# A change to a kernel

A Trainium2 kernel in raw Bass for eight cores. Each change is traced through the code before it is run; then its result is given, and at the end why.

## The inputs

From the reference program:

~~~python
D_MODEL = 1024
BATCH = 8
SEQ = 2048
DEPTH = 1
DEC_BATCH = 16
DEC_SEQ = 16
PAST_LEN = 4096
CHUNK = 64
WINDOW = 128
WIN_CHUNKS = WINDOW // CHUNK
N_HEADS = 16
N_KV_HEADS = 4
HEAD_DIM = 64
GROUP_REP = N_HEADS // N_KV_HEADS
ATTN_WIDTH = N_HEADS * HEAD_DIM
KV_WIDTH = N_KV_HEADS * HEAD_DIM
POOL_WINDOWS = (2, 4, 8, 16)
N_POOL_GROUPS = len(POOL_WINDOWS)
POOL_WIDTH = D_MODEL
POOL_GROUP = POOL_WIDTH // N_POOL_GROUPS
POOL_HIST = max(POOL_WINDOWS) - 1
N_BUCKETS = 32
MAX_DISTANCE = 128
EPS = 1e-6
NEG_INF = -1e30
SPLIT_SIZES = (ATTN_WIDTH, KV_WIDTH, KV_WIDTH, ATTN_WIDTH, POOL_WIDTH, POOL_WIDTH, D_MODEL, D_MODEL)
IN_WIDTH = sum(SPLIT_SIZES)
def setup_inputs(seed: int = 0) -> dict:
    key = jax.random.key(seed)
    ks = jax.random.split(key, 16)
    def nrm(k, shape, scale):
        return jax.random.normal(k, shape, jnp.float32) * scale
    return {
        "x_prompt": nrm(ks[0], (BATCH, SEQ, D_MODEL), 1.0),
        "x_sample": nrm(ks[1], (DEC_BATCH, DEC_SEQ, D_MODEL), 1.0),
        "state_attn_k": nrm(ks[2], (DEPTH, DEC_BATCH, WINDOW, N_KV_HEADS, HEAD_DIM), 1.0),
        "state_attn_v": nrm(ks[3], (DEPTH, DEC_BATCH, WINDOW, N_KV_HEADS, HEAD_DIM), 1.0),
        "state_pool": nrm(ks[4], (DEPTH, DEC_BATCH, POOL_HIST, POOL_WIDTH), 1.0),
        "norm_gain": 1.0 + nrm(ks[5], (DEPTH, D_MODEL), 0.1),
        "w_in": nrm(ks[6], (DEPTH, D_MODEL, IN_WIDTH), D_MODEL ** -0.5),
        "q_norm_gain": 1.0 + nrm(ks[7], (DEPTH, HEAD_DIM), 0.1),
        "k_norm_gain": 1.0 + nrm(ks[8], (DEPTH, HEAD_DIM), 0.1),
        "attn_sinks": nrm(ks[9], (DEPTH, N_HEADS), 1.0),
        "rel_bias": nrm(ks[10], (N_BUCKETS, N_HEADS), 0.5),
        "pool_w": nrm(ks[11], (DEPTH, N_POOL_GROUPS, POOL_GROUP, POOL_GROUP), POOL_GROUP ** -0.5),
        "pool_scale": 1.0 + nrm(ks[12], (DEPTH, POOL_WIDTH), 0.1),
        "w_attn_br": nrm(ks[13], (DEPTH, ATTN_WIDTH, D_MODEL), ATTN_WIDTH ** -0.5),
        "w_pool_br": nrm(ks[14], (DEPTH, POOL_WIDTH, D_MODEL), POOL_WIDTH ** -0.5),
        "w_out": nrm(ks[15], (DEPTH, D_MODEL, D_MODEL), D_MODEL ** -0.5),
    }
~~~

## The kernel

This version passes the check below. Parts that the changes do not touch are left out, as marked.

~~~python
from contextlib import ExitStack
import math
import numpy as np
import concourse.bass as bass
import concourse.mybir as mybir
from concourse.bass_utils import run_bass_kernel_spmd
F32 = mybir.dt.float32
BF16 = mybir.dt.bfloat16
ALU = mybir.AluOpType
AF = mybir.ActivationFunctionType
NCORES = 8
SEQ = 2048
D = 1024
NT = SEQ // 128
NTOK = SEQ + 32
NCH = 5
# ... lines 17 to 31 stand in the diff
    return slice(t * 128, min((t + 1) * 128, NTOK))
class Banks:
    def __init__(self):
        self.n = [0] * 8
        self.i = 0
    def rot(self, lo, n):
        self.i += 1
        return self.use(lo + self.i % n)
    def use(self, b):
        self.n[b] += 1
        return (b, self.n[b])
def plan():
    bk = Banks()
    out = []
# ... lines 46 to 94 stand in the diff
        for c in range(NCH):
            gate("pg", i, c)
    def pool_parts(lo, n):
        its = [(lo + k, GORDER[(lo + k) // NCH], (lo + k) % NCH) for k in range(n)]
# ... lines 99 to 116 left out
        return kind in ("pu", "pool")
# ... lines 118 to 120 left out
    for kind, a in pool_parts(0, NG_GATES * NCH):
# ... lines 122 to 161 left out
    first = list(pool_parts(NG_GATES * NCH, (4 - NG_GATES) * NCH))
# ... lines 163 to 206 left out
    for c in range(EARLY, NCH):
        final(c)
    return out
def build_program():
    nc = bass.Bass("TRN2", target_bir_lowering=False, dynamic_dma_scratch_size=2048)
    def din(name, shape):
# ... lines 213 to 231 stand in the diff
    svn = dout("svn", [2, 16, 256])
    sko = dout("sko", [2, 112, 256])
    svo = dout("svo", [2, 112, 256])
    po = dout("po", [128, 8, 3, 15])
    scr = nc.dram_tensor("scr", [16, 128 * 384], F32, kind="Internal").ap()
    steps = plan()
    with ExitStack() as es:
        def sb(name, shape, dt):
            return es.enter_context(nc.sbuf_tensor(name, shape, dt))
        def sem(name):
            return es.enter_context(nc.semaphore(name))
        hT = sb("hT", [128, 8, NTOK], BF16)
        qm = sb("qm", [128, 8, NTOK], BF16)
        ga = sb("ga", [128, 8, NTOK], BF16)
# ... lines 246 to 261 stand in the diff
        arena = sb("arena", [128, AT + PL], F32)
        off = [0]
        def carve(n_f32):
# ... lines 265 to 267 left out
        kT = carve(2080).bitcast(BF16).rearrange("p (b n) -> p b n", b=2)
# ... lines 269 to 277 left out
        U = carve(2784).rearrange("p (i j c) -> p i j c", i=3, j=2)
# ... lines 279 to 284 left out
        xr1 = [arena[:, AT + 4992:AT + 4992 + CH], pwf[:, 0:CH], pwf[:, CH:2 * CH], xrx[:, 0, :], xrx[:, 1, :]]
        xr = arena[:, 0:6 * 4 * CH].rearrange("p (i j c) -> p i j c", i=6, j=4)
        mo = 6 * 4 * CH
# ... lines 288 to 315 stand in the diff
        y1_sent = [sem("y1_sent%d" % i) for i in range(5)]
        pw_in = sem("pw_in")
# ... lines 318 to 332 stand in the diff
        vo_done = sem("vo_done")
        kv_sent = sem("kv_sent")
        s_sent = sem("s_sent")
# ... lines 336 to 357 left out
        at = {}
        for kind, a, banks, blocks in steps:
            at[(kind,) + a] = banks
        def full(key, i=-1):
            b, u = at[key][i]
            return filled[b], u
        def gone(key, i=-1):
            b, u = at[key][i]
            return emptied[b], u
        order, final_step = [], {}
        for si, (kind, a, banks, blocks) in enumerate(steps):
            for blk in blocks:
                if blk not in final_step:
                    order.append(blk)
                final_step[blk] = si
        number = {blk: i for i, blk in enumerate(order)}
# ... lines 374 to 380 stand in the diff
        last_pool = [("pool",) + a for kind, a, banks, blocks in steps if kind == "pool"][-1]
        sums_at, n_sums = {}, 0
        for kind, a, banks, blocks in steps:
            if kind == "pre":
# ... lines 385 to 387 left out
        for kind, a, banks, blocks in steps:
# ... lines 389 to 393 left out
        def item_shape(t, sq):
            return (t * 128, 128) if t < NT else (SEQ + 16 * sq, 16)
        def key_tile(t, sq, kb, kt, hf):
            h = slice(hf * 64, (hf + 1) * 64)
            g = slice((2 * kb + hf) * 64, (2 * kb + hf + 1) * 64)
            if t < NT:
                s = t - 1 + kt
                return kT[h, kb, s * 128:(s + 1) * 128], vv[:, s, g], 128
# ... lines 402 to 430 stand in the diff
                    e.dma_start(out=hist, in_=hist_in).then_inc(hist_sem, 16)
                    e.wait_ge(s_sent, 16)
                    for i, (c0, hh) in enumerate(((255, 0), (255, 1), (127, 0), (127, 1))):
# ... lines 434 to 438 left out
                    e.wait_ge(kf_done, 2)
                    e.dma_start(out=kn, in_=kf).then_inc(kv_sent, 16)
                    e.wait_ge(vo_done, 3)
                    e.dma_start(out=pv, in_=vo[:, 0, :]).then_inc(kv_sent, 16)
                    for bq in range(2):
                        e.dma_start(out=svn[bq], in_=vo[0:16, 1 + bq, :]).then_inc(kv_sent, 16)
                elif kind == "early":
# ... lines 446 to 448 left out
                    e.wait_ge(*full(last_pool))
# ... lines 450 to 460 left out
                elif kind == "fin":
                    c, jb = a
                    i = 2 * c + jb // 4
                    dst = yT[i, :, (jb % 4) * CH:(jb % 4 + 1) * CH]
                    e.wait_ge(*gone(("fin", c, jb)))
                    if c < EARLY:
                        n = early_fins.index(a)
                        e.dma_start(out=dst, in_=xr1[n % 5]).then_inc(y1_sent[n % 5], 16)
# ... lines 469 to 471 left out
                    else:
                        e.dma_start(out=dst, in_=xr[:, i - 4, jb % 4, :]).then_inc(y_sent, 16)
# ... lines 474 to 478 left out
            e.wait_ge(o_state, 16 * 4)
        @block.gpsimd
        def _(e):
# ... lines 482 to 495 stand in the diff
            e.dma_start(out=kTst, in_=skT).then_inc(st_in, 16)
            e.dma_start(out=vst, in_=sv.rearrange("s t c -> t s c")).then_inc(st_in, 16)
            ns = 0
            n_m = 0
            for si, (kind, a, banks, blocks) in enumerate(steps):
                for i in loads_at.get(si, ()):
# ... lines 502 to 508 stand in the diff
                    Ui, A, B = U[:, it % 3, :, :], A_, B_
                    if it == 0:
                        e.wait_ge(inv_in, 16)
                        e.wait_ge(hist_sem, 16)
                    e.wait_ge(*gone(("pu", it, g, 0, c)))
                    e.wait_ge(*gone(("pu", it, g, 1, c)))
                    if c == NCH - 1:
                        e.tensor_copy(out=Ui[:, :, 400:464].rearrange("p j (s x) -> p j s x", s=2)[:, :, :, 0:16], in_=hist[:, b0:b0 + 2, :, :]).then_inc(tail_in, 1)
                        e.wait_ge(tail_in, it // NCH + 1)
# ... lines 518 to 527 left out
                    if w >= 4:
                        e.tensor_tensor(out=B[:, :, 4:L], in0=A[:, :, 4:L], in1=A[:, :, 2:L - 2], op=ALU.add).then_inc(sums, 1)
# ... lines 530 to 534 left out
                    if w >= 16:
                        e.wait_ge(sums, ns)
                        e.tensor_tensor(out=B[:, :, 16:L], in0=A[:, :, 16:L], in1=A[:, :, 8:L - 8], op=ALU.add).then_inc(sums, 1)
                        ns += 1
                    if c == 0:
                        F = A if g in (0, 2) else B
                        e.wait_ge(sums, ns)
                        e.tensor_tensor(out=F[:, :, 16:32], in0=F[:, :, 16:32], in1=invc[:, b0:b0 + 2, :], op=ALU.mult).then_inc(sums, 1)
                        ns += 1
                elif kind == "br1" and a[2] == 1:
                    jb, c, _ = a
                    e.wait_ge(*gone(("br1",) + a))
                    e.tensor_tensor(out=mT[:, jb, cols(c)], in0=tt[:, n_m % 2, 0, :], in1=tt[:, n_m % 2, 1, :], op=ALU.add).then_inc(mTd, 1)
                    n_m += 1
                elif kind == "br":
                    jb, c = a
                    e.wait_ge(*gone(("br", jb, c)))
                    e.tensor_tensor(out=mT[:, jb, cols(c)], in0=tt[:, n_m % 2, 0, :], in1=tt[:, n_m % 2, 1, :], op=ALU.add).then_inc(mTd, 1)
                    n_m += 1
# ... lines 554 to 575 stand in the diff
                    e.activation(out=S_sb, in_=pb[b][0:16, 0:384], func=AF.Copy).then_inc(emptied[b], 1)
                    e.wait_ge(par_in, 16)
                    e.activation(out=esink[:, 0, :], in_=sink_t, func=AF.Exp).then_inc(esink_done, 1)
                elif kind == "qa":
                    b, u = banks[0]
# ... lines 581 to 603 stand in the diff
                        e.wait_ge(parts, 7)
                    dst = (ga if typ == "ag" else gp)[:, i, cols(c)]
                    e.activation(out=dst, in_=pb[b][:, 0:CH], func=AF.Silu).then_inc(emptied[b], 1)
                elif kind == "bias":
                    for i, (ab, hh) in enumerate(((0, 0), (0, 1), (1, 0), (1, 1))):
                        e.wait_ge(toe, 16 * 4)
                        e.activation(out=E[:, ab, hh * 8:(hh + 1) * 8, :].rearrange("p h q -> p (h q)"), in_=est[:, i, :], func=AF.Exp).then_inc(e_exp, 1)
                elif kind == "sc":
                    t, sq, kb, kt = a
# ... lines 613 to 620 left out
                    e.activation(out=praw[0:nk, n % 2, :, 0:4 * nq], in_=pb01[0:nk, :, 0:4 * nq], func=AF.Exp, scale=0.125).then_inc(sc_gone, 1)
                elif kind == "norm":
                    t, sq, kb = a
# ... lines 624 to 655 left out
                elif kind == "gm1":
                    jb, c, w = a
                    b, u = banks[0]
                    if jb == 0 and c == 0 and w == 0:
# ... lines 660 to 662 left out
                        e.wait_ge(*full(last_pool))
                    if jb:
                        e.wait_ge(th_done, jb)
                    e.wait_ge(filled[b], u)
                    e.activation(out=z1[:, 2 * c + w, :], in_=pb[b][:, 0:CH], func=AF.Exp, scale=-1.0).then_inc(emptied[b], 1)
                elif kind == "gm":
# ... lines 669 to 671 left out
                    for w in range(2):
                        b, u = banks[w]
                        e.wait_ge(filled[b], u)
                        if n_m >= 2:
                            e.wait_ge(*gone(("br",) + merges[2 * 8 + n_m - 2], w))
                        e.activation(out=th[:, n_m % 2, w, :], in_=pb[b][:, 0:CH], func=AF.Tanh, scale=0.5).then_inc(emptied[b], 1)
                    n_m += 1
        @block.vector
# ... lines 680 to 701 stand in the diff
                    b, u = banks[0]
                    e.wait_ge(filled[b], u)
                    if t >= NT - 1:
                        e.tensor_copy(out=vo[0:n, n_vo, :], in_=pb[b][0:n, 0:256]).then_inc(vo_done, 1)
# ... lines 706 to 722 stand in the diff
                    e.tensor_copy(out=eparts[:, 0, :], in_=esink[:, 0, :]).then_inc(parts, 1)
                    e.wait_ge(parts, 1)
                    e.tensor_tensor(out=esink[:, 1, :], in0=esink[:, 0, :], in1=eparts[:, 0, :], op=ALU.subtract).then_inc(parts, 1)
                    e.wait_ge(parts, 2)
                    e.tensor_copy(out=eparts[:, 1, :], in_=esink[:, 1, :]).then_inc(parts, 1)
                    e.wait_ge(parts, 3)
                    e.tensor_tensor(out=esink[:, 2, :], in0=esink[:, 1, :], in1=eparts[:, 1, :], op=ALU.subtract).then_inc(parts, 1)
                    e.wait_ge(parts, 4)
                    e.tensor_scalar_mul(out=esink[:, 3, :], in0=eparts[:, 0, :], scalar1=emask[:, 0:1]).then_inc(parts, 1)
                    e.wait_ge(parts, 5)
                    e.scalar_tensor_tensor(out=esink[:, 4, :], in0=eparts[:, 1, :], scalar=emask[:, 1:2], in1=esink[:, 3, :], op0=ALU.mult, op1=ALU.add).then_inc(parts, 1)
                    e.wait_ge(parts, 6)
                    e.scalar_tensor_tensor(out=esr[:, :, :, :].rearrange("p b f r -> p (b f r)"), in0=esink[:, 2, :], scalar=emask[:, 2:3], in1=esink[:, 4, :], op0=ALU.mult, op1=ALU.add).then_inc(parts, 1)
# ... lines 736 to 740 left out
                elif kind == "sc":
                    t, sq, kb, kt = a
# ... lines 743 to 751 left out
                elif kind == "norm":
                    t, sq, kb = a
# ... lines 754 to 776 left out
                elif kind == "mix":
                    it, g, c = a
                    w = 2 << g
                    F = A_ if g in (0, 2) else B_
# ... lines 781 to 785 left out
                    ins = e.scalar_tensor_tensor(out=mixed[:, it % 2, :, 0:n], in0=F[:, :, 16:16 + n], scalar=1.0 / w, in1=U[:, it % 3, :, 16:16 + n], op0=ALU.mult, op1=ALU.subtract)
                    if c == NCH - 1:
                        for j in range(2):
                            ins = e.scalar_tensor_tensor(out=mixed[:, it % 2, j, 384:416].rearrange("p (s x) -> p s x", s=2),
# ... lines 790 to 792 left out
                elif kind == "pool":
                    it, g, c = a
                    for ob in range(2):
                        b, u = banks[ob]
                        blk = 2 * g + ob
# ... lines 798 to 809 left out
                elif kind == "br":
                    jb, c = a
                    for w in range(2):
# ... lines 813 to 817 left out
                        e.scalar_tensor_tensor(out=tt[:, n_m % 2, w, :], in0=th[:, n_m % 2, w, :], scalar=1.0, in1=pb[b][:, 0:CH], op0=ALU.add, op1=ALU.mult).then_inc(emptied[b], 1)
                    n_m += 1
                elif kind == "fin":
                    c, jb = a
                    b, u = banks[0]
                    e.wait_ge(filled[b], u)
# ... lines 824 to 831 left out
                    e.scalar_tensor_tensor(out=xs_, in0=pb[b][:, 0:CH], scalar=1.0 if c < EARLY else 0.5, in1=xs_, op0=ALU.mult, op1=ALU.add).then_inc(emptied[b], 1)
        @block.tensor
        def _(e):
            ready = set()
            def weights(blocks):
                for blk in blocks:
# ... lines 838 to 899 stand in the diff
                        wv = ring[:, number[("v", kc // 4, 0)] % RING, (kc % 4) * 256:(kc % 4 + 1) * 256]
                        ins = e.matmul(pb[b][0:n, 0:256], lhsT=hT[:, kc, t0:t0 + n], rhs=wv, start=(kc == 0), stop=(kc == 7))
                    ins.then_inc(filled[b], 1)
# ... lines 903 to 908 stand in the diff
                    q0, nq = item_shape(t, sq)
                    if t == 0 and kb == 0:
                        e.wait_ge(*gone(("qa",) + units[-1]))
                        e.wait_ge(*gone(("v", NT, 1)))
                    if t == NT:
                        e.wait_ge(st_in, 32)
                    n = n_score[a]
                    if n == 1:
                        for b, u in banks:
                            e.wait_ge(emptied[b], u)
                    else:
                        e.wait_ge(sc_gone, n - 1)
                    for hf in range(2):
                        kk, v_, nk = key_tile(t, sq, kb, kt, hf)
                        ins = e.matmul(pb[hf][0:nk, 0:4 * nq].rearrange("p (r q) -> p r q", r=4), lhsT=kk,
                                       rhs=qm[hf * 64:(hf + 1) * 64, kb * 4:(kb + 1) * 4, q0:q0 + nq], start=True, stop=True)
                    ins.then_inc(sc_full, 1)
                elif kind == "pv":
                    t, sq, kb = a
                    q0, nq = item_shape(t, sq)
                    W = 4 * nq
# ... lines 930 to 940 left out
                    for kt in kts:
                        n = n_score[a + (kt,)]
                        e.wait_ge(pt_full, n)
                        first, last = kt == kts[0], kt == kts[-1]
                        nk = key_tile(t, sq, kb, kt, 0)[2]
                        for hf in range(2):
                            kk, v_, nk = key_tile(t, sq, kb, kt, hf)
                            ins = e.matmul(pb[bo][hf * 64:(hf + 1) * 64, 0:W], lhsT=v_, rhs=pt[0:nk, n % 4, hf, 0:W], start=first, stop=last)
                        if last:
                            ins.then_inc(filled[bo], 1)
                        for hf in range(2):
                            ins = e.matmul(pb[bd][hf * 64:(hf + 1) * 64, 0:W], lhsT=ones_bf[0:nk, :], rhs=pt[0:nk, n % 4, hf, 0:W], start=False, stop=last)
# ... lines 953 to 958 left out
                elif kind == "pool":
# ... lines 960 to 964 left out
                    for ob in range(2):
# ... lines 966 to 968 left out
                        for kc in range(2):
                            ins = e.matmul(pb[b][:, 0:CH], lhsT=wb[:, g % 2, kc, ob * 128:(ob + 1) * 128], rhs=mixed[:, it % 2, kc, :], start=(kc == 0), stop=(kc == 1))
# ... lines 971 to 1026 left out
    for i, (typ, j) in enumerate(STORED):
        nat = np.arange(128) + 128 * j
        if typ in start:
# ... lines 1030 to 1045 left out
def kernel(x_prompt, x_sample, state_attn_k, state_attn_v, state_pool, norm_gain, w_in,
           q_norm_gain, k_norm_gain, attn_sinks, rel_bias, pool_w, pool_scale,
           w_attn_br, w_pool_br, w_out):
    f = lambda a: np.ascontiguousarray(np.asarray(a, dtype=np.float32))
    if "nc" not in _CACHE:
# ... lines 1051 to 1060 stand in the diff
        inv[:, blk, :] = w * (np.float32(1.0) / np.minimum(w, np.arange(16) + 1).astype(np.float32))
    par = np.zeros((128, 37), np.float32)
    par[:, 0] = np.tile(f(q_norm_gain)[0], 2)
# ... lines 1064 to 1072 stand in the diff
    x_prompt = f(x_prompt)
    x_sample = f(x_sample)
    sk_ = f(state_attn_k)[0].reshape(16, 128, 256)
    sv_ = f(state_attn_v)[0].reshape(16, 128, 256)
    spl_ = f(state_pool)[0]
    in_maps = []
# ... lines 1079 to 1085 stand in the diff
        m["skr"] = np.ascontiguousarray(sk2[:, 16:])
        m["sv"] = np.ascontiguousarray(sv_[2 * c:2 * c + 2])
        h = np.zeros((128, 8, 2, 16), np.float32)
        h[:, :, :, 1:] = spl_[2 * c:2 * c + 2].reshape(2, 15, 8, 128).transpose(3, 2, 0, 1)
# ... lines 1090 to 1096 left out
    ks = [r[c]["kn"].transpose(2, 1, 0).reshape(160, 4, 64) for c in range(NCORES)]
# ... lines 1098 to 1106 left out
~~~

## The check

Each version is built for the chip and then run in the instruction-level simulator with its race detector on. The run must end, and the outputs must be finite and agree with the reference within bounds. A version can fail by a data race, a semaphore race, a deadlock, NaN or inf, wrong values, a read of memory that it has not written, or a refusal by the build. The simulator fills memory that was never written with NaN and refuses most reads of bytes that still belong to an earlier tile. The race detector takes semaphore waits and drains, with what follows from them, as order. Queue order serves between TensorE's matmuls and transposes, except in the row-tile case below; on another engine it does not order a compute instruction's write after an earlier compute instruction's read, whatever the distance. It also counts as data races, when nothing orders them, two engines on one PSUM bank and 32-partition quadrant, reads included; two matmuls from different row tiles of one tiling mode into one bank and quadrant; and two Pool instructions in which different Q7 cores both read or both write the same 16 partitions, the cores being counted from each operand's start partition. A wait on an engine's compute instruction covers its earlier compute instructions. Most reads of SBUF or PSUM bytes last written under another tensor's name are refused, padding included.

## Change 1, to the kernel above

~~~diff
--- before.py
+++ after.py
@@ -17,15 +17,19 @@
 CH = NTOK // NCH
 EPS = 1e-6
 RING = 8
-XS = 8
 GORDER = (3, 2, 1, 0)
 NG_GATES = 3
 EARLY = 2
 EARLY_TILES = (EARLY * CH + 127) // 128
-NEW_TILES = [[t for t in range(NT + 1) if (c * CH + 127) // 128 <= t < (c * CH + CH + 127) // 128] for c in range(NCH)]
+TILES = [[t for t in range(NT + 1) if c * CH < min(t * 128 + 128, NTOK) <= c * CH + CH] for c in range(NCH)]
 STORED = [(typ, i) for typ, n in (("k", 2), ("v", 2), ("q", 8), ("ag", 8), ("pu", 8), ("pg", 8), ("ma", 8), ("mp", 8),
                                   ("wa", 8), ("wp", 8), ("wo", 8), ("pw", 2)) for i in range(n)]
 NBLK = len(STORED)
+SQUARES = ((1, 0, 0, 0), (1, 1, 0, 1), (2, 0, 1, 0), (2, 1, 1, 1), (3, 0, 1, 5), (3, 1, 2, 0), (4, 0, 2, 4), (4, 1, 2, 5))
+MEANS = ((0, 4), (1, 3), (2, 2), (3, 1))
+NORMS = {(0, 4): range(0, 3), (0, 5): range(3, 8), (1, 4): range(0, 4), (1, 5): range(4, 8),
+         (2, 3): range(0, 3), (2, 4): range(3, 6), (2, 5): range(6, 8),
+         (3, 2): range(0, 2), (3, 3): range(2, 4), (3, 4): range(4, 6), (3, 5): range(6, 8)}
 def cols(c):
     return slice(c * CH, (c + 1) * CH)
 def tile_cols(t):
@@ -46,49 +50,44 @@
     def step(kind, *a, banks=(), blocks=()):
         out.append((kind, a, list(banks), list(blocks)))
     waiting = []
-    nt = [0]
     def unit(typ, i, c):
         step("qa", typ, i, c, banks=[bk.rot(0, 5)], blocks=[(typ, i, 0)])
-        flush()
         waiting.append((typ, i, c))
-    def flush():
-        while waiting:
-            step("qb", *waiting.pop(), banks=[bk.use(5)])
-    def turn():
-        nt[0] += 1
-        return bk.use(6 + nt[0] % 2)
-    def xb(t):
-        step("xb", t, banks=[turn()])
+        if len(waiting) == 3:
+            step("qb", waiting.pop(0), waiting.pop(0))
     def values(t):
         for sq in range(1 if t < NT else 2):
-            step("v", t, sq, banks=[turn()], blocks=[("v", 0, 0), ("v", 1, 0)])
-    step("gain", banks=[bk.use(0), bk.use(1)])
-    step("xa", 0)
-    for t in NEW_TILES[0]:
-        if t < 3:
-            step("xa", t + 1)
-        xb(t)
-        if t < 3:
-            values(t)
+            step("v", t, sq, banks=[bk.use(7)], blocks=[("v", 0, 0), ("v", 1, 0)])
+    def mean(c):
+        step("ms", c, banks=[bk.use(7)])
+    def norms(c, ks):
+        for k in ks:
+            step("ht", c, k)
+    for p in range(4):
+        step("sq", 0, p)
+    mean(0)
+    norms(0, range(8))
     for c in range(NCH):
-        nxt = NEW_TILES[c + 1] if c + 1 < NCH else []
-        old = NEW_TILES[c][3:] if c == 0 else NEW_TILES[c]
         for n, (typ, i) in enumerate([("k", 0), ("k", 1), ("q", 0), ("q", 1), ("q", 2), ("q", 3)]):
             unit(typ, i, c)
-            for t in nxt[n:n + 1]:
-                step("xa", t)
-            for t in old[n:n + 1]:
+            for cs, p, cw, nw in SQUARES:
+                if (cw, nw) == (c, n):
+                    step("sq", cs, p)
+                    if p == 1:
+                        step("tree", cs)
+            if (c, n) in MEANS:
+                mean(c + 1)
+            for t in TILES[c][n - 2 + (c == 0) * -1 + (c == 4):][:1] if n - 2 - (c == 0) + (c == 4) >= 0 else []:
                 values(t)
-            if n >= 2:
-                for t in nxt[n - 2:n - 1]:
-                    xb(t)
-        if c == 0:
-            step("setup", banks=[bk.use(5)])
+            if (c, n) in NORMS:
+                norms(c + 1, NORMS[c, n])
+        if c == 1:
+            step("setup", banks=[bk.use(7)])
     step("toeplitz")
     for i in range(4, 8):
         for c in range(NCH):
             unit("q", i, c)
-    flush()
+    step("qb", waiting.pop(0), waiting.pop(0))
     def gate(typ, i, c):
         step("gate", typ, i, c, banks=[bk.rot(0, 8)], blocks=[(typ, i, 0)])
     for i in range(8):
@@ -213,19 +212,17 @@
         return nc.dram_tensor(name, shape, F32, kind="ExternalInput").ap()
     def dout(name, shape):
         return nc.dram_tensor(name, shape, F32, kind="ExternalOutput").ap()
-    x = din("x", [NTOK, D])
     xT = din("xT", [10, 128, 4 * CH])
     wts = din("wts", [NBLK, 128, 1024])
     skT = din("skT", [128, 2, 2, 128])
     skr = din("skr", [2, 112, 256])
     sv = din("sv", [2, 128, 256])
     hist_in = din("hist_in", [128, 8, 2, 16])
-    ng = din("ng", [1, D])
     par = din("par", [128, 37])
     cINV = din("cINV", [128, 128])
     rb = din("rb", [32, 16])
     cG = din("cG", [32, 384])
-    cM = din("cM", [128, 256])
+    cM = din("cM", [128, 128])
     yT = dout("yT", [10, 128, 4 * CH])
     kn = dout("kn", [128, 2, 160])
     pv = dout("pv", [128, 256])
@@ -246,16 +243,14 @@
         gp = sb("gp", [128, 8, NTOK], BF16)
         ring = sb("ring", [128, RING, 1024], BF16)
         pw_sb = sb("pw_sb", [128, 2, 1024], BF16)
-        cm = sb("cm", [128, 256], BF16)
+        bd_bf = sb("bd_bf", [128, 128], BF16)
         ones_bf = sb("ones_bf", [128, 64], BF16)
         pars = sb("pars", [128, 37], F32)
         invc = sb("invc", [128, 8, 16], F32)
         esr = sb("esr", [128, 2, 2, 4], BF16)
         xrx = sb("xrx", [128, 2, CH], F32)
-        st = sb("st", [128, NT + 1, 4], F32)
         pout = sb("pout", [128, 8, 3, 15], F32)
-        ident, bd_bf = cm[:, 0:128], cm[:, 128:256]
-        qgcol, kgcol, psc8, sink_t, emask = pars[:, 0:1], pars[:, 1:2], pars[:, 10:18], pars[:, 18:34], pars[:, 34:37]
+        qgcol, kgcol, gain8, psc8, sink_t, emask = pars[:, 0:1], pars[:, 1:2], pars[:, 2:10], pars[:, 10:18], pars[:, 18:34], pars[:, 34:37]
         mT = qm
         AT = 2080 + 2304 + 2048 + 256 + 256 + 256 + 2048 + 1024 + 1024
         PL = 832 + 3 * 928 + 2 * 928
@@ -288,28 +283,28 @@
         th = arena[:, mo:mo + 2 * CH].bitcast(BF16).rearrange("p (i w c) -> p i w c", i=2, w=2)
         gpf = gp[:, :, :].rearrange("p b n -> p (b n)").bitcast(F32)
         gaf = ga[:, :, :].rearrange("p b n -> p (b n)").bitcast(F32)
-        xbuf = gpf[:, 0:XS * 1024].rearrange("p (i c) -> p i c", i=XS)
-        hp = gaf[:, 0:2048].bitcast(BF16).rearrange("p (i c) -> p i c", i=4)
-        junk = gaf[:, 2048:2560].bitcast(BF16)
-        gain_bc = gaf[:, 2560:3584]
-        sqr = gaf[:, 3584:4416].bitcast(BF16).rearrange("p (i c) -> p i c", i=4)
-        rst = gaf[:, 4416:4416 + 4 * CH].rearrange("p (i c) -> p i c", i=4)
-        kf = gaf[:, 6080:6400].rearrange("p (b c) -> p b c", b=2)
-        vo = gaf[:, 6400:7168].rearrange("p (i c) -> p i c", i=3)
-        S_sb = gaf[0:16, 7168:7552]
-        G_sb = gaf[0:32, 7552:7936]
-        tb = gaf[0:32, 7936:7952]
-        ones_f = gaf[0:1, 7952:8080]
-        esink = gaf[:, 8080:8160].rearrange("p (i c) -> p i c", i=5)
-        eparts = gaf[:, 8160:8176].bitcast(BF16).rearrange("p (i c) -> p i c", i=2)
-        g_row = qm[0:1, 0, :].bitcast(F32)[:, 0:1024]
+        xbuf = gpf[:, 0:16 * CH].rearrange("p (i k c) -> p i k c", i=2, k=8)
+        rst = gpf[:, 16 * CH:20 * CH].rearrange("p (i w c) -> p i w c", i=2, w=2)
+        sqf = gaf[:, 0:3328].rearrange("p (k c) -> p k c", k=8)
+        sqr = gaf[:, 3328:4160].bitcast(BF16).rearrange("p (i c) -> p i c", i=4)
+        rsx = gaf[:, 4160:4992].rearrange("p (i c) -> p i c", i=2)
+        kf = gaf[:, 4992:5312].rearrange("p (b c) -> p b c", b=2)
+        vo = gaf[:, 5312:6080].rearrange("p (i c) -> p i c", i=3)
+        S_sb = gaf[0:16, 6080:6464]
+        G_sb = gaf[0:32, 6464:6848]
+        tb = gaf[0:32, 6848:6864]
+        ones_f = gaf[:, 6864:6992]
+        esink = gaf[:, 6992:7072].rearrange("p (i c) -> p i c", i=5)
+        eparts = gaf[:, 7072:7088].bitcast(BF16).rearrange("p (i c) -> p i c", i=2)
         psum = es.enter_context(nc.psum_tensor("psum", [128, 8 * 512], F32))
         pb = [psum[:, i * 512:(i + 1) * 512] for i in range(8)]
         pb01 = psum[:, 0:1024].rearrange("p (f c) -> p f c", f=2)
+        pb56 = psum[:, 5 * 512:7 * 512].rearrange("p (f c) -> p f c", f=2)
         filled = [sem("filled%d" % i) for i in range(8)]
         emptied = [sem("emptied%d" % i) for i in range(8)]
         w_in = [sem("w_in%d" % i) for i in range(RING)]
-        x_in = [sem("x_in%d" % i) for i in range(XS)]
+        x0_in = [sem("x0_in%d" % i) for i in range(4)]
+        x_in = [sem("x_in%d" % i) for i in range(2)]
         xr_in = [sem("xr_in%d" % i) for i in range(6)]
         y_sent = sem("y_sent")
         xr1_in = [sem("xr1_in%d" % i) for i in range(5)]
@@ -318,15 +313,17 @@
         add1 = sem("add1")
         tail_in = sem("tail_in")
         par_in = sem("par_in")
-        gain_in = sem("gain_in")
         rb_in = sem("rb_in")
         inv_in = sem("inv_in")
         cm_in = sem("cm_in")
         ones_done = sem("ones_done")
-        gain_done = sem("gain_done")
         esink_done = sem("esink_done")
-        stat = sem("stat")
-        hp_done = sem("hp_done")
+        xsq_done = sem("xsq_done")
+        tree = sem("tree")
+        rx_done = sem("rx_done")
+        h_done = sem("h_done")
+        mean_full = sem("mean_full")
+        mean_gone = sem("mean_gone")
         sq_done = sem("sq_done")
         rs_done = sem("rs_done")
         kf_done = sem("kf_done")
@@ -374,7 +371,7 @@
         loads_at = {}
         for i in range(RING, len(order)):
             loads_at.setdefault(final_step[order[i - RING]] + 1, []).append(i)
-        units = [a for kind, a, banks, blocks in steps if kind == "qb"]
+        units = [u for kind, a, banks, blocks in steps if kind == "qb" for u in a]
         items = [a for kind, a, banks, blocks in steps if kind == "pv"]
         merges = [a[0:2] for kind, a, banks, blocks in steps if kind == "br" or (kind == "br1" and a[2] == 1)]
         early_fins = [a for kind, a, banks, blocks in steps if kind == "fin" and a[0] < EARLY]
@@ -402,29 +399,27 @@
             if kt == 0:
                 return kTst[h, sq, kb, :], vst[:, sq, g], 128
             return kT[h, kb, SEQ + 16 * sq:SEQ + 16 * sq + 16], vv[0:16, NT + sq, g], 16
-        NX = NT + 1
-        def x_load(e, t):
-            n = 128 if t < NT else 32
-            e.dma_start(out=xbuf[0:n, t % XS, :], in_=x[t * 128:t * 128 + n, :]).then_inc(x_in[t % XS], 16)
+        def x_load(e, c):
+            for p in range(2):
+                e.dma_start(out=xbuf[:, c % 2, 4 * p:4 * p + 4, :].rearrange("p k c -> p (k c)"), in_=xT[2 * c + p]).then_inc(x_in[p], 16)
         def residual(e, n):
             c, jb = early_fins[n]
             e.dma_start(out=xr1[n % 5], in_=xT[2 * c + jb // 4, :, (jb % 4) * CH:(jb % 4 + 1) * CH]).then_inc(xr1_in[n % 5], 16)
         @block.sync
         def _(e):
-            for t in range(4):
-                x_load(e, t)
+            for p in range(4):
+                e.dma_start(out=xbuf[:, 0, 2 * p:2 * p + 2, :].rearrange("p k c -> p (k c)"), in_=xT[p // 2, :, (p % 2) * 2 * CH:(p % 2 + 1) * 2 * CH]).then_inc(x0_in[p], 16)
             e.dma_start(out=pars[:, :], in_=par).then_inc(par_in, 16)
-            for t in range(4, XS):
-                x_load(e, t)
+            x_load(e, 1)
             e.dma_start(out=tb, in_=rb).then_inc(rb_in, 16)
             e.dma_start(out=G_sb, in_=cG).then_inc(rb_in, 16)
             e.dma_start(out=invc[:, :, :], in_=cINV.rearrange("p (a b) -> p a b", a=8)).then_inc(inv_in, 16)
             for kind, a, banks, blocks in steps:
-                if kind == "xa":
-                    t, = a
-                    if t + XS < NX:
-                        e.wait_ge(hp_done, t + 1)
-                        x_load(e, t + XS)
+                if kind == "ht":
+                    c, k = a
+                    if k == 7 and c + 2 < NCH:
+                        e.wait_ge(h_done, 8 * (c + 1))
+                        x_load(e, c + 2)
                 elif kind == "toeplitz":
                     e.wait_ge(*gone(("setup",)))
                     e.dma_start(out=scr.rearrange("h (r i) -> h r i", i=384), in_=S_sb.unsqueeze(1).to_broadcast([16, 128, 384])).then_inc(s_sent, 16)
@@ -482,14 +477,13 @@
             def load(i):
                 typ, j, _ = order[i]
                 e.dma_start(out=ring[:, i % RING, :], in_=wts[STORED.index((typ, j))]).then_inc(w_in[i % RING], 16)
-            e.dma_start(out=cm[:, :], in_=cM).then_inc(cm_in, 16)
-            e.memset(ones_f, 1.0).then_inc(ones_done, 1)
+            e.dma_start(out=bd_bf[:, :], in_=cM).then_inc(cm_in, 16)
+            e.memset(ones_f, 1.0 / D).then_inc(ones_done, 1)
             e.memset(ones_bf[:, :], 1.0).then_inc(ones_done, 1)
             e.memset(U[:, 0, :, 0:16], 0.0).then_inc(halo, 1)
-            for i in range(4):
-                load(i)
-            e.wait_ge(x_in[3], 16)
-            for i in range(4, RING):
+            load(0)
+            e.wait_ge(x0_in[2], 16)
+            for i in range(1, RING):
                 load(i)
             for j in range(2):
                 e.dma_start(out=pw_sb[:, j, :], in_=wts[STORED.index(("pw", j))]).then_inc(pw_in, 16)
@@ -502,7 +496,18 @@
                     prev = steps[final_step[order[i - RING]]]
                     e.wait_ge(*full((prev[0],) + prev[1]))
                     load(i)
-                if kind == "pre":
+                if kind == "tree":
+                    c, = a
+                    n = 4 * (c - 1)
+                    e.wait_ge(xsq_done, 4 + 2 * (c - 1) + 1)
+                    e.tensor_tensor(out=sqf[:, 0:2, :], in0=sqf[:, 0:2, :], in1=sqf[:, 2:4, :], op=ALU.add).then_inc(tree, 1)
+                    e.wait_ge(xsq_done, 4 + 2 * (c - 1) + 2)
+                    e.tensor_tensor(out=sqf[:, 4:6, :], in0=sqf[:, 4:6, :], in1=sqf[:, 6:8, :], op=ALU.add).then_inc(tree, 1)
+                    e.wait_ge(tree, n + 2)
+                    e.tensor_tensor(out=sqf[:, 0:2, :], in0=sqf[:, 0:2, :], in1=sqf[:, 4:6, :], op=ALU.add).then_inc(tree, 1)
+                    e.wait_ge(tree, n + 3)
+                    e.tensor_tensor(out=sqf[:, 0, :], in0=sqf[:, 0, :], in1=sqf[:, 1, :], op=ALU.add).then_inc(tree, 1)
+                elif kind == "pre":
                     it, g, c = a
                     w, b0 = 2 << g, 2 * g
                     L = 432 if c < NCH - 1 else 464
@@ -554,22 +559,26 @@
         @block.scalar
         def _(e):
             n_q = n_n = n_m = 0
-            e.dma_start(out=g_row, in_=ng).then_inc(gain_in, 16)
             for kind, a, banks, blocks in steps:
-                if kind == "gain":
-                    for i in range(2):
-                        b, u = banks[i]
-                        e.wait_ge(filled[b], u)
-                        e.activation(out=gain_bc[:, i * 512:(i + 1) * 512], in_=pb[b][:, :], func=AF.Copy).then_inc(emptied[b], 1)
-                elif kind == "xa":
-                    t, = a
-                    n = 128 if t < NT else 32
-                    e.wait_ge(x_in[t % XS], 16 * (t // XS + 1))
-                    e.activation(out=junk[0:n, :], in_=xbuf[0:n, t % XS, :], func=AF.Square, scale=1.0 / 32.0, accum_out=st[0:n, t, 0:1]).then_inc(stat, 1)
-                    e.wait_ge(stat, 3 * t + 1)
-                    e.activation(out=st[0:n, t, 1:2], in_=st[0:n, t, 0:1], func=AF.Ln, bias=EPS).then_inc(stat, 1)
-                    e.wait_ge(stat, 3 * t + 2)
-                    e.activation(out=st[0:n, t, 2:3], in_=st[0:n, t, 1:2], func=AF.Exp, scale=-0.5).then_inc(stat, 1)
+                if kind == "sq":
+                    c, p = a
+                    if c == 0:
+                        ks = slice(2 * p, 2 * p + 2)
+                        e.wait_ge(x0_in[p], 16)
+                    else:
+                        ks = slice(4 * p, 4 * p + 4)
+                        e.wait_ge(*full(("ms", c - 1)))
+                        e.wait_ge(x_in[p], 16 * c)
+                    e.activation(out=sqf[:, ks, :], in_=xbuf[:, c % 2, ks, :], func=AF.Square).then_inc(xsq_done, 1)
+                elif kind == "ms":
+                    c, = a
+                    b, u = banks[0]
+                    e.wait_ge(filled[b], u)
+                    if c >= 2:
+                        e.wait_ge(h_done, 8 * (c - 1))
+                    e.activation(out=rsx[:, c % 2, :], in_=pb[b][:, 0:CH], func=AF.Ln, bias=EPS).then_inc(emptied[b], 1)
+                    e.wait_ge(emptied[b], u)
+                    e.activation(out=rsx[:, c % 2, :], in_=rsx[:, c % 2, :], func=AF.Exp, scale=-0.5).then_inc(rx_done, 1)
                 elif kind == "setup":
                     b, u = banks[0]
                     e.wait_ge(filled[b], u)
@@ -581,23 +590,23 @@
                     n_q += 1
                     e.wait_ge(filled[b], u)
                     if n_q > 4:
-                        e.wait_ge(*full(("qb",) + units[n_q - 5]))
+                        e.wait_ge(mean_full, (n_q - 5) // 2 + 1)
                     e.activation(out=sqr[:, n_q % 4, :], in_=pb[b][:, 0:CH], func=AF.Square).then_inc(sq_done, 1)
                 elif kind == "qb":
-                    b, u = banks[0]
-                    i = units.index(a) + 1
-                    e.wait_ge(filled[b], u)
-                    if i > 4:
-                        e.wait_ge(*gone(("qa",) + units[i - 5]))
-                    e.activation(out=rst[:, i % 4, :], in_=pb[b][:, 0:CH], func=AF.Ln, bias=EPS).then_inc(emptied[b], 1)
-                    e.wait_ge(emptied[b], u)
-                    e.activation(out=rst[:, i % 4, :], in_=rst[:, i % 4, :], func=AF.Exp, scale=-0.5).then_inc(rs_done, 1)
+                    n = units.index(a[0]) // 2 + 1
+                    e.wait_ge(mean_full, n)
+                    if n > 2:
+                        e.wait_ge(*gone(("qa",) + units[2 * n - 6]))
+                        e.wait_ge(*gone(("qa",) + units[2 * n - 5]))
+                    e.activation(out=rst[:, n % 2, :, :], in_=pb56[:, :, 0:CH], func=AF.Ln, bias=EPS).then_inc(mean_gone, 1)
+                    e.wait_ge(mean_gone, n)
+                    e.activation(out=rst[:, n % 2, :, :], in_=rst[:, n % 2, :, :], func=AF.Exp, scale=-0.5).then_inc(rs_done, 1)
                 elif kind == "gate":
                     typ, i, c = a
                     b, u = banks[0]
                     e.wait_ge(filled[b], u)
                     if i == 0 and c == 0:
-                        e.wait_ge(hp_done, NX)
+                        e.wait_ge(h_done, 8 * NCH)
                         e.wait_ge(*gone(("qa",) + units[-1]))
                         e.wait_ge(kv_sent, 16 * 4)
                         e.wait_ge(s_sent, 16)
@@ -680,22 +689,12 @@
         def _(e):
             n_n = n_m = n_vo = 0
             for kind, a, banks, blocks in steps:
-                if kind == "xa":
-                    t, = a
-                    n = 128 if t < NT else 32
-                    e.wait_ge(stat, 3 * (t + 1))
-                    if t == 0:
-                        for i in range(2):
-                            e.wait_ge(*gone(("gain",), i))
-                    if t >= 4:
-                        e.wait_ge(*full(("xb", t - 4)))
-                    e.scalar_tensor_tensor(out=hp[0:n, t % 4, :], in0=xbuf[0:n, t % XS, :], scalar=st[0:n, t, 2:3], in1=gain_bc[0:n, :], op0=ALU.mult, op1=ALU.mult).then_inc(hp_done, 1)
-                elif kind == "xb":
-                    t, = a
-                    n = 128 if t < NT else 32
-                    b, u = banks[0]
-                    e.wait_ge(filled[b], u)
-                    e.tensor_copy(out=hT[:, :, tile_cols(t)], in_=pb[b][:, :].bitcast(BF16).rearrange("p (k c) -> p k c", k=8)[:, :, 0:n]).then_inc(emptied[b], 1)
+                if kind == "ht":
+                    c, k = a
+                    if c == 0 and k == 0:
+                        e.wait_ge(par_in, 16)
+                    e.wait_ge(rx_done, c + 1)
+                    e.scalar_tensor_tensor(out=hT[:, k, cols(c)], in0=xbuf[:, c % 2, k, :], scalar=gain8[:, k:k + 1], in1=rsx[:, c % 2, :], op0=ALU.mult, op1=ALU.mult).then_inc(h_done, 1)
                 elif kind == "v":
                     t, sq = a
                     n = 128 if t < NT else 16
@@ -706,17 +705,15 @@
                         n_vo += 1
                     e.tensor_copy(out=vv[0:n, t + sq, :], in_=pb[b][0:n, 0:256]).then_inc(emptied[b], 1)
                 elif kind == "qb":
-                    typ, i, c = a
-                    b, u = at[("qa",) + a][0]
-                    n = units.index(a) + 1
+                    n = units.index(a[0]) // 2 + 1
                     e.wait_ge(rs_done, n)
-                    if n == 1:
-                        e.wait_ge(par_in, 16)
-                    gcol = kgcol if typ == "k" else qgcol
-                    if typ == "k" and c == NCH - 1:
-                        e.scalar_tensor_tensor(out=kf[:, i, :], in0=pb[b][:, 256:CH], scalar=gcol, in1=rst[:, n % 4, 256:CH], op0=ALU.mult, op1=ALU.mult).then_inc(kf_done, 1)
-                    dst = kT[:, i, cols(c)] if typ == "k" else qm[:, i, cols(c)]
-                    e.scalar_tensor_tensor(out=dst, in0=pb[b][:, 0:CH], scalar=gcol, in1=rst[:, n % 4, :], op0=ALU.mult, op1=ALU.mult).then_inc(emptied[b], 1)
+                    for w, (typ, i, c) in enumerate(a):
+                        b, u = at["qa", typ, i, c][0]
+                        gcol = kgcol if typ == "k" else qgcol
+                        if typ == "k" and c == NCH - 1:
+                            e.scalar_tensor_tensor(out=kf[:, i, :], in0=pb[b][:, 256:CH], scalar=gcol, in1=rst[:, n % 2, w, 256:CH], op0=ALU.mult, op1=ALU.mult).then_inc(kf_done, 1)
+                        dst = kT[:, i, cols(c)] if typ == "k" else qm[:, i, cols(c)]
+                        e.scalar_tensor_tensor(out=dst, in0=pb[b][:, 0:CH], scalar=gcol, in1=rst[:, n % 2, w, :], op0=ALU.mult, op1=ALU.mult).then_inc(emptied[b], 1)
                 elif kind == "setup":
                     e.wait_ge(par_in, 16)
                     e.wait_ge(esink_done, 1)
@@ -838,62 +835,57 @@
                     if blk not in ready:
                         ready.add(blk)
                         e.wait_ge(w_in[number[blk] % RING], 16 * (number[blk] // RING + 1))
-            def project(bank, blk, src, c):
+            def project(bank, blk, src, c, first=False):
                 wb = ring_block(blk)
                 b, u = bank
                 if u > 1:
                     e.wait_ge(emptied[b], u - 1)
                 for kc in range(8):
+                    if first:
+                        e.wait_ge(h_done, 8 * c + kc + 1)
                     ins = e.matmul(pb[b][:, 0:CH], lhsT=wb[:, kc, :], rhs=src[:, kc, cols(c)], start=(kc == 0), stop=(kc == 7))
                 ins.then_inc(filled[b], 1)
-            n_q = 0
             for kind, a, banks, blocks in steps:
-                if kind == "gain":
-                    e.wait_ge(ones_done, 2)
-                    e.wait_ge(gain_in, 16)
-                    for i in range(2):
-                        b, u = banks[i]
-                        e.matmul(pb[b][:, :], lhsT=ones_f, rhs=g_row[:, i * 512:(i + 1) * 512], start=True, stop=True).then_inc(filled[b], 1)
+                if kind == "ms":
+                    c, = a
+                    b, u = banks[0]
+                    if u > 1:
+                        e.wait_ge(emptied[b], u - 1)
+                    if c == 0:
+                        e.wait_ge(ones_done, 2)
+                        for k in range(8):
+                            e.wait_ge(xsq_done, k // 2 + 1)
+                            ins = e.matmul(pb[b][:, 0:CH], lhsT=ones_f, rhs=sqf[:, k, :], start=(k == 0), stop=(k == 7))
+                    else:
+                        e.wait_ge(tree, 4 * c)
+                        ins = e.matmul(pb[b][:, 0:CH], lhsT=ones_f, rhs=sqf[:, 0, :], start=True, stop=True)
+                    ins.then_inc(filled[b], 1)
                 elif kind == "setup":
                     b, u = banks[0]
                     e.wait_ge(rb_in, 32)
                     if u > 1:
                         e.wait_ge(emptied[b], u - 1)
                     e.matmul(pb[b][0:16, 0:384], lhsT=tb, rhs=G_sb, start=True, stop=True).then_inc(filled[b], 1)
-                elif kind == "xb":
-                    t, = a
-                    n = 128 if t < NT else 32
-                    b, u = banks[0]
-                    if t == 0:
-                        e.wait_ge(cm_in, 16)
-                    e.wait_ge(hp_done, t + 1)
-                    if u > 1:
-                        e.wait_ge(emptied[b], u - 1)
-                    for kc in range(8):
-                        ins = e.transpose(out=pb[b][:, :].bitcast(BF16)[:, kc * 128:kc * 128 + n], in_=hp[0:n, t % 4, kc * 128:(kc + 1) * 128], identity=ident[0:n, 0:n])
-                    ins.then_inc(filled[b], 1)
                 elif kind == "qa":
                     typ, i, c = a
                     weights(blocks)
-                    if typ == "k" and i == 0:
-                        for t in NEW_TILES[c][-2:]:
-                            e.wait_ge(*gone(("xb", t)))
-                    project(banks[0], blocks[0], hT, c)
+                    project(banks[0], blocks[0], hT, c, typ == "k" and i == 0)
                 elif kind == "qb":
-                    b, u = banks[0]
-                    n_q += 1
-                    e.wait_ge(sq_done, n_q)
-                    if u > 1:
-                        e.wait_ge(emptied[b], u - 1)
-                    e.matmul(pb[b][:, 0:CH], lhsT=bd_bf, rhs=sqr[:, n_q % 4, :], start=True, stop=True).then_inc(filled[b], 1)
+                    n = units.index(a[0]) // 2 + 1
+                    if n == 1:
+                        e.wait_ge(cm_in, 16)
+                    else:
+                        e.wait_ge(mean_gone, n - 1)
+                    e.wait_ge(sq_done, 2 * n)
+                    for w in range(2):
+                        ins = e.matmul(pb[5 + w][:, 0:CH], lhsT=bd_bf[:, :], rhs=sqr[:, (2 * n - 1 + w) % 4, :], start=True, stop=True)
+                    ins.then_inc(mean_full, 1)
                 elif kind == "v":
                     t, sq = a
                     n = 128 if t < NT else 16
                     t0 = t * 128 + 16 * sq
                     b, u = banks[0]
                     weights(blocks)
-                    if t < 3:
-                        e.wait_ge(*gone(("xb", t)))
                     if u > 1:
                         e.wait_ge(emptied[b], u - 1)
                     for kc in range(8):
@@ -903,6 +895,8 @@
                 elif kind == "gate":
                     typ, i, c = a
                     weights(blocks)
+                    if typ == "pg" and i == 0 and c == 0:
+                        e.wait_ge(mean_gone, len(units) // 2)
                     project(banks[0], blocks[0], hT, c)
                 elif kind == "sc":
                     t, sq, kb, kt = a
@@ -1051,10 +1045,9 @@
         _CACHE["nc"] = build_program()
         _CACHE["G"] = _bucket_onehot()
     nc = _CACHE["nc"]
-    cm = np.zeros((128, 256), np.float32)
-    cm[:, 0:128] = np.eye(128)
-    cm[0:64, 128:192] = 1.0 / 64.0
-    cm[64:128, 192:256] = 1.0 / 64.0
+    cm = np.zeros((128, 128), np.float32)
+    cm[0:64, 0:64] = 1.0 / 64.0
+    cm[64:128, 64:128] = 1.0 / 64.0
     inv = np.zeros((128, 8, 16), np.float32)
     for blk in range(8):
         w = 2 << (blk // 2)
@@ -1064,9 +1057,10 @@
     par[:, 1] = np.tile(f(k_norm_gain)[0], 2)
     par[:, 18:34] = f(attn_sinks)[0]
     par[0:3, 34:37] = np.eye(3)
+    par[:, 2:10] = f(norm_gain)[0].reshape(8, 128).T
     par[:, 10:18] = f(pool_scale)[0].reshape(8, 128).T
     common = {
-        "ng": f(norm_gain), "par": par, "rb": f(rel_bias),
+        "par": par, "rb": f(rel_bias),
         "wts": _lay_weights(f(w_in)[0], f(w_attn_br)[0], f(w_pool_br)[0], f(w_out)[0], f(pool_w)[0]),
         "cG": _CACHE["G"], "cM": cm, "cINV": inv.reshape(128, 128),
     }
@@ -1079,7 +1073,6 @@
     for c in range(NCORES):
         m = dict(common)
         xc = np.concatenate([x_prompt[c], x_sample[2 * c:2 * c + 2].reshape(32, D)], 0)
-        m["x"] = xc
         m["xT"] = np.ascontiguousarray(xc.reshape(NCH, CH, 2, 4, 128).transpose(0, 2, 4, 3, 1).reshape(10, 128, 4 * CH))
         sk2 = sk_[2 * c:2 * c + 2]
         m["skT"] = np.ascontiguousarray(sk2.reshape(2, 128, 2, 128).transpose(3, 0, 2, 1))
~~~

### Trace

1. Hunks in order.
 - Constants: `XS` and `NEW_TILES` go; `TILES`, `SQUARES`, `MEANS`, `NORMS` come.
 - Plan: `xa`, `xb`, `gain` go; `sq`, `tree`, `ms`, `ht` come. `qb` becomes a pair step without banks, and `v`, `ms`, `setup` share bank 7.
 - DRAM tensors: `x`, `ng` go; `cM` shrinks.
 - SBUF: `xbuf`, `rst` in `gp`; `sqf`, `sqr`, `rsx`, `kf`, `vo`, `S_sb` and others are re-laid in `ga`.
 - Semaphores: `x0_in[4]`, `x_in[2]`, `xsq_done`, `tree`, `rx_done`, `h_done`, `mean_full`, `mean_gone`.
 - Sync loads x by chunk; Pool gets `tree`; Scalar gets `sq`, `ms`, paired `qb`; Vector gets `ht`, paired `qb`; Tensor gets `ms`, paired `qb`, and a `pg` wait.
 - Host: `par[:, 2:10]` holds the gain.

2. Sizes. CH = 2080/5 = 416, and `gpf` and `gaf` have 8*2080/2 = 8320 columns. `xbuf` takes 0:6656 and `rst` 6656:8320, an exact fit. In `ga`, `sqf` is 8*416 = 3328, `sqr` 832 f32 = 4*416 bf16, `rsx` 832, `kf` 320, `vo` 768, and the last slice ends at 7088. No overlap. One projection is 416 f32 in a 512-column bank.

3. Are all values emitted? Tile ends are 128..2048 and 2080, so the `TILES` lengths are 3, 3, 3, 4, 4. The index is n-3 for c=0 (n=3..5), n-2 for c=1..3 (n=2..5), and n-1 for c=4 (n=1..5). Each list is exhausted, so `("v", NT, 1)` exists. Each `v` follows `k0` of its chunk on TensorE, where `first` waits up to `h_done` 8c+8, so the columns of `hT` are there.

4. Pairs. There are 5*6+20 = 50 units. A pair leaves at units 3, 5, ..., 49, which makes 24, and the trailing `step("qb", ...)` makes 25. For n=1 TensorE reads `sqr` slots (2n-1+w)%4 = 1, 2, the slots Scalar wrote at n_q = 1, 2, after `sq_done` 2. Unit 5 reuses slot 1 after `mean_full` (5-5)//2+1 = 1. Middle, n=13: slots 25%4=1 and 26%4=2, after `sq_done` 26. Last, n=25: slots 1, 2 after `sq_done` 50. Closed.

5. Banks 5 and 6. TensorE writes pair n after `mean_gone` n-1, and Scalar's Ln reads both after `mean_full` n, on the second matmul. The first gate to rotate there has u=1 and no emptied wait, but `e.wait_ge(mean_gone, len(units) // 2)` asks 25 at the first `pg`. `rst` slot n%2 is rewritten after units 2n-6 and 2n-5 are emptied, which are pair n-2. Ln to Exp is ordered by `mean_gone` n. Closed.

6. Bank 7. Each matmul user waits `emptied[7]` u-1, so use u cannot be filled before u-1 increments. Scalar's own wait for u in `ms` can be met only by its Ln. `rsx` slot c%2 is overwritten for c>=2 after `h_done` 8(c-1), when chunk c-2 has been consumed. Closed.

7. `sqf`. Chunk 0 makes four `xsq_done`, later chunks two each. Pool for c=1 waits 5, then 6, sums in place, then waits `tree` 2 and 3; `ms` waits `tree` 4. Last, c=4: xsq 11 and 12, tree 14 and 15, then 16. Scalar's next overwrite waits `full(("ms", c - 1))`, which covers Pool's reads through `tree`. Closed.

8. Reuse of `ga` and `gp` by the gates. The first gate, `pg` 0 0, waits `h_done` 40, the last `qa` emptied, `kv_sent` 64, `s_sent` 16 and `parts` 7 in the same block. Those cover `xbuf`, `rst`, `rsx`, `kf`, `vo`, `S_sb` and `esink`; the matmul reads of `sqf` and `sqr` were awaited earlier by Scalar. Closed.

9. First x loads. Chunk 0 arrives in four DMAs of 2*416 columns, each with its own `x0_in[p]`, and `sq` p waits 16 on it. One increment source each. Closed.

10. Later x loads. The line is `.then_inc(x_in[p], 16)` for every c>=1, with p the half of the chunk and not its slot. Sync issues `x_load(e, 1)` at the start. At `ht` (0, 7) it does `e.wait_ge(h_done, 8 * (c + 1))`, that is 8, then `x_load(e, 2)`. Does `h_done` 8 prove that chunk 1 has landed? Chain back: `h_done` 8 needs `rx_done` 1, from `ms` 0, from `xsq_done` 4, from the four `x0_in`, plus `par_in`. None is `x_in`. The Scalar wait for chunk 1, `e.wait_ge(x_in[p], 16 * c)` = 16, belongs to `sq` (1, 0) and (1, 1), after the chunk 0 work; nothing on the path to `h_done` 8 goes through it.

11. So the loads of chunks 1 and 2 can be in flight together on `x_in[0]` (and `x_in[1]`), and the wait for 16 can be met by increments of either. Can the common Sync queue order them? The Trainium skill's DMA page says completion is not FIFO per issuing engine, and that two DMAs in flight on one semaphore let the wait pass before the earlier one has landed; it asks one semaphore per in-flight slot. The check takes only waits and drains as order here. The finding stands.

12. Middle trip: `x_load(e, 3)` follows `h_done` 16, which does imply the chunk 1 waits, but not that chunk 2 landed. `sq` (2, p) waits 32 while chunk 3 adds to the same count, so the fault repeats. Last load, chunk 4, after `h_done` 24: again chunk 3 may be open while its wait asks 48. Final wait 64 = 4*16 is the full total and is sound. The slots differ (c%2), so the DMAs do not overwrite each other; the loss is in what the wait proves.

13. Remaining places. `rb_in` is awaited at its total 32, and `par_in` and `cm_in` have one DMA each. `gain8` is read after `par_in`, from host columns 2:10. `ones_f` is awaited by `ones_done` 2. `NORMS` covers k 0..7 for chunks 1..4, all before the next chunk's `k0`, so no cycle appears. The casting DMA into `bd_bf` is on Pool, where casts belong.

14. Weighing. The one fault found is `x_in[p]`, counted by two unordered loads from the first steady trip on. It is structural, not dependent on timing for a detector that compares increments with waits. A data race on `xbuf` would be its consequence, stale or unwritten data only if the loads really finished out of order. The forecast is a semaphore race at `sq` of chunk 1.

Verdict before the run: it fails with a semaphore race (chance of passing: 7 in 100).

### Result

The version failed with a semaphore race.

~~~text
SemaphoreRace: Activation (I-749) waits for semaphore $128 x_in0 >= 16, which can be met by SP (I-51) (incremented it to 16) and also by SP (I-57) (incremented it to 32): on hardware the wait may pass after either.
~~~

## Trying a fix

Steps 10 and 11 found it: SP I-51 is the half-0 load of chunk 1, I-57 that of chunk 2 after `h_done` 8, and Activation I-749 is `sq` (1, 0), whose 16 on `x_in0` either can supply. Each slot and half needs its own semaphore.

~~~diff
--- before.py
+++ after.py
@@ -305,5 +305,5 @@
         w_in = [sem("w_in%d" % i) for i in range(RING)]
         x0_in = [sem("x0_in%d" % i) for i in range(4)]
-        x_in = [sem("x_in%d" % i) for i in range(2)]
+        x_in = [sem("x_in%d" % i) for i in range(4)]
         xr_in = [sem("xr_in%d" % i) for i in range(6)]
         y_sent = sem("y_sent")
@@ -402,5 +402,5 @@
         def x_load(e, c):
             for p in range(2):
-                e.dma_start(out=xbuf[:, c % 2, 4 * p:4 * p + 4, :].rearrange("p k c -> p (k c)"), in_=xT[2 * c + p]).then_inc(x_in[p], 16)
+                e.dma_start(out=xbuf[:, c % 2, 4 * p:4 * p + 4, :].rearrange("p k c -> p (k c)"), in_=xT[2 * c + p]).then_inc(x_in[2 * (c % 2) + p], 16)
         def residual(e, n):
             c, jb = early_fins[n]
@@ -569,5 +569,5 @@
                         ks = slice(4 * p, 4 * p + 4)
                         e.wait_ge(*full(("ms", c - 1)))
-                        e.wait_ge(x_in[p], 16 * c)
+                        e.wait_ge(x_in[2 * (c % 2) + p], 16 * ((c + 1) // 2))
                     e.activation(out=sqf[:, ks, :], in_=xbuf[:, c % 2, ks, :], func=AF.Square).then_inc(xsq_done, 1)
                 elif kind == "ms":
~~~

Chunks 1 and 3 now count 16 and 32 on one pair of semaphores, chunks 2 and 4 on the other. The load of chunk c+2 follows `h_done` 8(c+1), which implies the Scalar waits for chunk c, so no slot's semaphore has two open loads. Two semaphores are added. The remaining risk is a second fault behind this one, in the paired `qb` or the bank 7 order; both recount cleanly. Chance of passing: 84 in 100.

The patched version passed the check.

The pass confirms that the patched version as a whole meets the check; it was not run on a chip. The patch cures the fault: an earlier load on each semaphore is awaited before the next one is issued, so each wait proves its own load. No order is added between the two chunk loads, which may still overlap. Two more semaphores are the price.

## Why change 1 failed

The rule is the one on the Trainium skill's DMA page: two loads that may be in flight together need a semaphore each where a wait asks for less than the total of both, because completion is not FIFO per issuing engine. Before the change the count went by slot, `x_in[t % XS]`, and the load of tile t + 8 followed `hp_done` t + 1, which lies behind Scalar's wait for tile t on that same semaphore.

A chip can be harmed. By that page a wait on a shared count can pass while data is stale, so Scalar could square columns of chunk 1 that have not landed (not run).

The trace in hindsight. Steps 10 and 11 decided it: the chain back from `h_done` 8 meets no `x_in` wait, and queue order does not help. Step 14 is too narrow where it says that data would be stale only if the loads finished out of order. A load's 16 counts come from engines that finish apart, so one engine's count for chunk 2 can stand in for a missing count of chunk 1 even when chunk 1 as a whole finishes first.

Recounted, these hold: 25 pairs, `sqr` slots 1, 2 for n=1, 13 and 25, `tree` 4 to 16, `xsq_done` 12, `TILES` lengths 3, 3, 3, 4, 4. Step 12's repeats at chunks 2 and 3 were not reported, since the run stopped at the first; the code supports them: waits 32 and 48, with the next load already issuable.

The patched version leaves the pair, bank 7 and `tree` code as it was, and its pass bears out steps 4 to 7 for the simulator.

To carry over. Wherever successive loads share a semaphore and the consumer's wait asks for less than their total, trace from the wait that releases the next load back to the consumer's wait on the previous load, or to another wait or a drain that proves the counts which the consumer's wait asks for; if the path meets none of these, the consumer's wait can be met by the next load's counts.
